# A change to a kernel

A Trainium2 kernel in raw Bass. Each change is traced through the code before it is run; then its result is given, and at the end why.

## The inputs

From the reference program:

~~~python
D_MODEL = 1024
BATCH = 1
SEQ = 256
DEPTH = 1
GRID_W = 64
CTX_LEN = 256
D_MIX = D_MODEL
D_FOURIER = D_MIX // 4
FOURIER_GROUPS = 4
D_FG = D_FOURIER // FOURIER_GROUPS
HEAD_DIM = 64
NA_HEADS = (D_MIX // 2) // HEAD_DIM
D_NA = NA_HEADS * HEAD_DIM
D_CONV = D_MIX - D_FOURIER - D_NA
CONV_WIDTH = 3
D_IN_PROJ = D_FOURIER + 3 * D_NA + 3 * D_CONV
NA_KH = 8
NA_KW = 16
NA_QB = 16
NA_KB = 32
N_GROUPS = 4
EXPERTS_PER_GROUP = 8
N_EXPERTS = N_GROUPS * EXPERTS_PER_GROUP
TOP_K = 2
D_EXPERT = 512
EPS = 1e-6
NEG_INF = -1e30
DEPTH_2 = 4
N_HEADS = D_MODEL // HEAD_DIM
SWA_KV_HEADS = max(1, N_HEADS // 8)
N_MIXERS = 3
SB_BLOCK = 128
MOBA_BLOCK = 256
MOBA_TOPK = 3
MOBA_QCHUNK = 16
SWA_WINDOW = 128
ROPE_THETA = 10000.0
D_FF = -(-8 * D_MODEL // (3 * 256)) * 256
_drawn_inputs = setup_inputs
def setup_inputs(seed=0):
    out = dict(first_inputs(seed))
    for name, value in second_inputs(seed + 1).items():
        if name != "x":
            out[name + "_2"] = value
    return out
def setup_inputs(seed=0):
    import zlib
    import numpy as np
    out = dict(_drawn_inputs(seed))
    spreads = {}
    factors = {'norm2': 2.68,
     'rpb': 8.0,
     'b_rg': 8.0,
     'b_re': 5.396,
     'norm_gain_2': 4.065,
     'moba_qk_gain_2': 8.0,
     'swa_qk_gain_2': 8.0,
     'swa_sinks_2': 200.0}
    for name, (base, spread) in spreads.items():
        noise = np.random.default_rng([zlib.crc32(name.encode()), seed]).standard_normal(out[name].shape)
        drawn = base * np.exp(spread * noise) if base else spread * noise
        out[name] = __import__('jax').numpy.asarray(drawn.astype(out[name].dtype))
    for name, factor in factors.items():
        out[name] = (out[name] * factor).astype(out[name].dtype)
    return out
~~~

## The kernel

This version passes the check below. Parts that the changes do not touch are left out, as marked.

~~~python
from contextlib import ExitStack
import numpy as np
import concourse.bass as bass
from concourse import mybir
F32 = mybir.dt.float32
F32R = mybir.dt.float32r
ALU = mybir.AluOpType
ACT = mybir.ActivationFunctionType
AX = mybir.AxisListType
P = 128
D = 1024
KT = D // P
# ... lines 13 to 27 left out
FT = DFF // P
GU = FT // 2
MODS = 6 * KT
RING = 3
SLOT = 4096
# ... lines 33 to 57 left out
PHASES = (
    [("ada_head", N_HEAD - 1, SLOT), ("mix", 2, SLOT), ("na", 3 * NA_PAIRS, SLOT), ("out_0", 2, SLOT), ("moe", 3 * E // 2, SLOT)]
    + [ph for i in range(LAYERS) for ph in
       (*((("kv", 1, 3 * KT * P), ("qs", 2, SLOT)) if KINDS[i] == "swa" else ((f"v_{i}", 2, SLOT), (f"qk_{i}", PAIRS // 2, SLOT))),
        (f"out_{i + 1}", 2, SLOT), (f"gu_{i}", GU, SLOT), (f"down_{i}", KT, FT * P))]
# ... lines 63 to 68 left out
def build(nc, ins, out):
    layers = range(LAYERS)
    ctx = ExitStack()
    with ctx:
# ... lines 73 to 86 left out
        xsq = sb("xsq", [P, KT, T])
        xn = sb("xn", [P, KT, T])
        hT = sb("hT", [P, KT, T])
# ... lines 90 to 115 left out
        bank = [ctx.enter_context(nc.psum_tensor(f"bank{i}", [P, 512], F32)) for i in range(8)]
        def cst(name, lo=0, n=None):
            a, b = CONST[name]
            return const[:, a + lo:(a + lo + n) if n else b]
        def vc(name, lo=0, n=None):
            a, b = VEC[name]
            return vec[:, a + lo:(a + lo + n) if n else b]
# ... lines 123 to 131 left out
        c2_spread = hT[:, :, :].rearrange("p k t -> p (k t)")[:, 0:D]
# ... lines 133 to 147 left out
        parts = (0, 7, 14, 18, FT)
        def split_views(ring, xsq, xn, hT, mixT, work, qk, qn, qr, vv):
            v = {"xsq": xsq, "hT": hT}
            v["whi"] = [(xn if f < 2 else mixT)[:, 4 * (f % 2):4 * (f % 2) + 4, :].rearrange("p a (b n) -> p (a b) n", n=P) for f in range(4)]
            v["whd"] = [b[:, 0:P * (hi - lo)] for b, lo, hi in zip(
                (flat(mixT)[:, 0:4 * T], flat(mixT)[:, 4 * T:], flat(vv), flat(work)[:, FT * T:]), parts, parts[1:])]
            v["hid_hi"] = [b[:, :].rearrange("p (t n) -> p t n", t=2) for b in (qk, qn, qr)] + [
                b[:, 2 * c:2 * c + 2, :] for b in (xn, hT) for c in range(4)]
            v["hid"] = flat(work)[:, 0:FT * T].rearrange("p (f t) -> p f t", f=FT)
            v["w_gu"] = lambda n, f: ring[n % RING][:, :].rearrange("p (k n) -> p k n", k=KT)[:, :, f * P:(f + 1) * P]
            v["w_piece"] = lambda n, f: ring[n % RING][:, f * KT * P:(f + 1) * KT * P]
            v["w_down"] = lambda n, f: ring[n % RING][:, parts[f] * P:parts[f + 1] * P]
            return v
        full = split_views(ring, xsq, xn, hT, mixT, work, qk, qn, qr, vv)
        part = split_views([as_parts(f"ring{s}", [P, SLOT]) for s in range(RING)],
                           *(as_parts(n, [P, KT, T]) for n in ("xsq", "xn", "hT", "mixT")), as_parts("work", [P, 3, 4 * 2 * T]),
                           *(as_parts(n, [P, 2 * T]) for n in ("qk", "qn", "qr")), as_parts("vv", [P, 4, P]))
        hid = full["hid"]
        acts = nc.alloc_sbuf_tensor_at("acts", [P, (offset["qr"] - offset["xsq"]) // 4 + 2 * T], F32R, offset=offset["xsq"])
        def tiles_at(name, n, at=0):
            at += (offset[name] - offset["xsq"]) // 4
            return acts[:, at:at + n * T].rearrange("p (k t) -> p k t", k=n)
        def both(a, b):
            first, second = (a, b) if a.offset < b.offset else (b, a)
            return bass.AP(a.tensor, first.offset, [a.ap[0], [second.offset - first.offset, 2], a.ap[-1]])
        part["xsq"], part["hT"], part["hid"] = tiles_at("xsq", KT), tiles_at("hT", KT), tiles_at("work", FT)
        part["hid_hi"] = [tiles_at(n, 2) for n in ("qk", "qn", "qr")] + [tiles_at(n, KT)[:, 2 * c:2 * c + 2, :] for n in ("xn", "hT") for c in range(4)]
# ... lines 175 to 177 left out
        w_out_hi = [t[:, :, :] for t in w_out_hi] + part["whi"][0:2]
# ... lines 179 to 187 left out
        xg = flat(xsq)[:, 0:KT * PACK * CAP].rearrange("p (k n) -> p k n", k=KT)
# ... lines 189 to 202 left out
        used = [sem(f"used{s}") for s in range(RING)]
# ... lines 204 to 239 left out
        w_hi, w_lo, h_hi, h_lo, f_hi, f_lo, tile_done = (
            sem(n) for n in ("w_hi", "w_lo", "h_hi", "h_lo", "f_hi", "f_lo", "tile_done"))
        ffn_silu, ffn_hid, gu_sum, half_added = sem("ffn_silu"), sem("ffn_hid"), sem("gu_sum"), sem("half_added")
# ... lines 243 to 246 left out
        def split_count(i, step, down=False):
            return (GU + KT) * i + (GU if down else 0) + step
        def wait_chunk(eng, n, r=0):
            eng.wait_ge(landed[n % RING], 16 * (n // RING + 1) + 16 * r)
        def wait_used(eng, n, r=0):
            eng.wait_ge(used[n % RING], n // RING + 1 + r)
        def steps(eng, lo, hi, body):
            rounds = (hi - lo) // RING
            if rounds >= 2:
                with eng.Fori(0, rounds) as r:
                    for s in range(RING):
                        body(lo + s, r)
            else:
                rounds = 0
            for step in range(lo + RING * rounds, hi):
# ... lines 262 to 264 left out
        def gu_sums(step, f):
            if step == 0 and f < 2:
                return gact[2][:, f, :]
            return gact[step % RING][:, f, :] if f < 2 else hid[:, 2 * step + f - 2, :]
        def halves_copied(i, step, f):
            return (4 * GU - 1) * i + 4 * step + f
        def gu_hi(step, f):
            if step == 0:
                return first_gu_hi[f] if f < 2 else w_out_hi[f - 2]
            return second_gu_hi[f] if step == 1 and f < 2 else part["whi"][f]
        def moe_branches(eng, expert, packed, before=None, last=None, rest=None):
# ... lines 276 to 369 left out
        w_pair_lo = [part["w_piece"](FIRST["na"], x) for x in range(3)]
        w_pair_hi = [part["whi"][0], part["whi"][1], w_out_hi[0]]
        ctx_tiles = nc.alloc_sbuf_tensor_at("ctx_parts", [P, 2, KT, T], F32R, offset=offset["ada_ring1"])
        x_parts, ctx_parts = (part["xsq"], part["hT"]), (ctx_tiles[:, 1, :, :], ctx_tiles[:, 0, :, :])
# ... lines 374 to 386 left out
        def _(sp):
# ... lines 388 to 394 left out
            for name, count, width in PHASES:
# ... lines 396 to 400 left out
                if name == "ada_head":
                    for step in range(count):
                        load(step, 0)
                        for dst, src, landed_in in between[step]:
                            sp.dma_start(dst, src).then_inc(landed_in, 16)
# ... lines 406 to 448 left out
                if name == "mix":
                    for dst, src, landed_in in behind:
                        sp.dma_start(dst, src).then_inc(landed_in, 16)
# ... lines 452 to 503 left out
        def _(pe):
            mm = nc.tensor.matmul
            def norm(e):
                b = norm_bank(e)
                for k in range(KT):
                    pe.wait_ge(sq_ready, tiles_before(e) + k + 1)
                    m = mm(b[:, 0:T], cst("ones"), xsq[:, k, :], start=k == 0, stop=k == KT - 1)
                m.then_inc(ssq_done, 1)
            def norm_of_sums(e):
                b = norm_bank(e)
                pe.wait_ge(sq_added, (KT - 2) * (e - 4))
                mm(b[:, 0:T], cst("ones"), xsq[:, 0, :], start=True, stop=False)
                pe.wait_ge(sq_ready, tiles_before(e) + KT)
                mm(b[:, 0:T], cst("ones"), xsq[:, KT - 1, :], start=False, stop=True).then_inc(ssq_done, 1)
            def norm_twice():
                pe.wait_ge(pool_made, 2)
                for k in range(KT):
                    pe.wait_ge(sq_ready, KT * 3 + k + 1)
                    a = mm(bank[3][:, 0:T], cst("ones"), xsq[:, k, :], start=k == 0, stop=k == KT - 1)
                    b = mm(bank[2][:, 0:T], norm_sq[:, k, :], xsq[:, k, :], start=k == 0, stop=k == KT - 1)
                a.then_inc(ssq_done, 1)
                b.then_inc(ssq_done, 1)
            def project(dst, w, lo, h, ready=None):
                for k in range(KT):
                    if ready is not None:
                        pe.wait_ge(h_ready, ready + k + 1)
                    m = mm(dst, w[:, k, lo:lo + P], h[:, k, :], start=k == 0, stop=k == KT - 1)
                return m
            def rows(dst, w, lo, n, h, t0=0, t1=TT, ready=None):
                for t in range(t0, t1):
                    for k in range(KT):
                        if ready is not None and t == t0:
                            pe.wait_ge(h_ready, ready + k + 1)
                        m = mm(dst[:, t, :], h[:, k, t * P:(t + 1) * P], w[:, k, lo:lo + n], start=k == 0, stop=k == KT - 1)
                return m
            def split_product(dst, w, x, start, stop, shared=False):
                for a, b in ((0, 0), (0, 1), (1, 0)):
                    m = mm(dst, w[a], x[b], start=start and (a, b) == (0, 0), stop=stop and a == 1, skip_group_check=shared)
                return m
            def wide_product(dst, w, x, start, stop):
# ... lines 544 to 550 stand in the diff
                return slot(n)[:, 0:KT * cols].rearrange("p (k n) -> p k n", k=KT)
            def spread_row():
                pe.wait_ge(pool_made, 3)
                pe.wait_ge(x_done, KT * 2 + 4)
                for c in range(2):
                    m = mm(bank[6 + c][:, :], cst("ones"), c2_spread[:, 512 * c:512 * (c + 1)], start=True, stop=True)
                m.then_inc(row_made, 1)
            def out_proj(i, last_output=None):
                for c in range(2):
                    n = FIRST[f"out_{i + 1}"] + c
                    for f in range(4):
                        if (c, f) == (1, 0):
                            pe.wait_ge(ada_taken, paired(i) + 1)
                        x = [(mix_hi[:, k, :], mix_lo[:, k, :]) for k in range(KT)]
                        hi_k, lo_k = ([t[:, k, :] for k in range(KT)] for t in (w_out_hi[f], part["w_gu"](n, f)))
                        if c == 0:
                            pe.wait_ge(attn_hi, out_splits(i) + f + 1)
                            for k in range(KT):
                                if (f, k) == (0, KT - 1):
                                    if last_output:
                                        last_output()
                                    pe.wait_ge(o_low, PAIRS * (i + 1))
                                high_product(bank[4 + f], hi_k[k], x[k], k == 0)
                        pe.wait_ge(attn_lo, out_splits(i) + 4 * c + f + 1)
                        for k in range(KT):
                            if c == 0:
                                m = low_product(bank[4 + f], lo_k[k], x[k], k == KT - 1)
                            else:
                                m = split_product(bank[f][:, 0:T], (hi_k[k], lo_k[k]), x[k], k == 0, k == KT - 1)
                        m.then_inc(y_done if f < 3 else used[n % RING], 1)
                        if (i, c, f) == (0, 1, 1):
                            spread_row()
            MIX_TILES = ((0, 0), (0, T), (2, 0), (2, T), (1, 0), (1, T), (6, 0), (7, 0))
            MIX_ORDER = (0, 1, 2, 3, 6, 7, 4, 5)
            def mix_out(d, k0, k1):
                c = d // 4
                n = FIRST["out_0"] + c
                b, at = MIX_TILES[d]
                cols = slice(d % 4 * P, (d % 4 + 1) * P)
                for step in range(k0, k1):
# ... lines 591 to 598 left out
                    m = split_product(bank[b][:, at:at + T], (w_hi_k, part["w_gu"](n, d % 4)[:, k, :]), (mixed_hi[k], mix_lo[:, k, :]),
# ... lines 600 to 611 left out
            def four_tiles(dst, c, w):
                for k in range(4):
                    for q in range(4):
                        kk = 4 * (q // 2) + k
                        m = mm(dst[32 * q:32 * q + 32, :], c[:, kk, :], w[:, kk, q % 2 * T:(q % 2 + 1) * T], start=k == 0, stop=k == 3)
                return m
            def ada(n, dst, r=0):
                wait_chunk(pe, n, r)
                four_tiles(dst, c_wide, chunk3(n, 512)).then_inc(used[n % RING], 1)
            def ada_columns(dst, row, c):
                out4 = dst.rearrange("p (h f c) -> p f h c", h=2, f=2)
# ... lines 623 to 625 left out
            def sum_rows(m, dst):
                pe.wait_ge(ada_sum, sums_before(m) + KT)
                for q in range(4):
                    r = mm(dst[32 * q:32 * q + 32, :], cst("ones", 0, 32), ada_buffer(m)[:, q * T:(q + 1) * T], start=True, stop=True)
                r.then_inc(ada_used, 1)
            def group_rows(g, place, lo=0, hi=GROUP):
                for c, m in enumerate(chunks_of(g)):
                    if not lo <= c < hi:
# ... lines 634 to 657 left out
            rows(bank[0][:, :].rearrange("p (t n) -> p t n", t=TT), chunk3(n, 512), 0, T, hT, ready=0).then_inc(mix_pe, 1)
            project(bank[1][:, 0:T], chunk3(n, 512), 256, hT)
            project(bank[1][:, T:2 * T], chunk3(n, 512), 384, hT).then_inc(used[n % RING], 1)
# ... lines 661 to 665 left out
            project(bank[2][:, 0:T], chunk3(n, 512), 0, hT)
            project(bank[2][:, T:2 * T], chunk3(n, 512), 128, hT).then_inc(mix_pe, 1)
            pe.wait_ge(rinv_ready, 2)
            project(bank[3][:, 0:T], chunk3(n, 512), 256, hT)
            project(bank[3][:, T:2 * T], chunk3(n, 512), 384, hT).then_inc(used[n % RING], 1)
# ... lines 671 to 678 left out
            def pair_project(dst, x, j, tokens, ready=None):
                pe.wait_ge(attn_lo, 3 * j + x + 1)
                lo = w_pair_lo[x].rearrange("p (k n) -> p k n", k=KT)
                for k in range(KT):
                    if ready is not None:
                        pe.wait_ge(h_lo, ready + k + 1)
                    m = split_product(dst, (w_pair_hi[x][:, k, :], lo[:, k, :]), tuple(t[:, k, :] for t in tokens), k == 0, k == KT - 1)
# ... lines 686 to 701 left out
            def na_pair(j, first, last):
# ... lines 703 to 720 left out
                if not last:
                    pair_project(bank[1][:, T:2 * T], 2, j, ctx_parts).then_inc(used[n0 % RING], 1)
                if last:
                    pe.wait_ge(na["v_ready"], j)
                    for lo in (0, 2):
                        for d in range(4, 6):
                            mix_out(d, lo, lo + 2)
# ... lines 728 to 754 left out
            for d in range(KT):
# ... lines 756 to 758 left out
                elif d % 4 == 3:
                    m.then_inc(used[(FIRST["out_0"] + d // 4) % RING], 1)
            norm(2)
            group_rows(0, "norm2", 0, 1)
            for k in range(KT):
                pe.wait_ge(h_ready, KT * 2 + k + 1)
                for t in range(TT):
                    m = mm(bank[0][:, t * (G + E):(t + 1) * (G + E)], hT[:, k, t * P:(t + 1) * P], wr[:, k, :],
                           start=(k, t) == (0, 0), stop=k == KT - 1, skip_group_check=True)
            m.then_inc(route_done, 1)
            for t in range(TT):
                for k in range(KT):
                    m = nc.tensor.transpose(bank[4 + 2 * t + k // 4][:, k % 4 * P:(k % 4 + 1) * P], hT[:, k, t * P:(t + 1) * P], cst("ident"))
# ... lines 772 to 789 left out
            def chunk_used(c, h):
                return ada_used if h else used[(n0 + c) % RING]
# ... lines 792 to 846 left out
            def expert(e, h, p):
                pe.wait_ge(comb_sel, e + 1)
                mm(bank[3][:, 0:T], cst("ones")[0:E, :], comb_e[:, 0:T], start=True, stop=True).then_inc(comb_bc, 1)
                w_gu = [expert_chunk(c, h, p).rearrange("p (k n) -> p k n", k=4) for c in range(2)]
                for f in range(FT_E):
                    if f == 3:
                        pe.wait_ge(moe_hid, 4 * e + 1)
                    for half in range(2):
                        for k in range(KT):
                            at = f * T + half * P
                            m = mm(bank[f % 3][:, half * T:(half + 1) * T], w_gu[k // 4][:, k % 4, at:at + P], hT[:, k, :],
# ... lines 858 to 862 left out
                for k in range(FT_E):
                    pe.wait_ge(moe_hid, 4 * e + k + 1)
                    for d in range(KT):
                        m = mm(bank[4 + d // 2][:, d % 2 * T:(d % 2 + 1) * T], w[:, k, d * P:(d + 1) * P], hid[:, k, :],
# ... lines 867 to 878 left out
            def rest():
                norm_twice()
                for i in layers:
# ... lines 882 to 888 left out
                    def sb_values(c):
                        for kk in range(4):
                            p = 4 * c + kk
                            hi = piece_hi[p % 3].rearrange("p (k n) -> p k n", k=2)
                            lo = part["w_piece"](piece_chunk(i, p), kk).rearrange("p (k n) -> p k n", k=2)
                            pe.wait_ge(attn_lo, piece_splits(i) + p + 1)
                            for k in range(2):
# ... lines 896 to 898 left out
                                for t in range(TT):
                                    m = split_product(bank[(1, 4)[c] + t][:, :],
                                                      tuple(part[x][:, at, t * P:(t + 1) * P] for x in ("xsq", "hT")),
                                                      (hi[:, k, :], lo[:, k, :]), at == 0, at == KT - 1)
                            m.then_inc(piece_used if kk < 3 else used[piece_chunk(i, p) % RING], 1)
                    def sb_queries(j):
                        for f in range(2):
                            p = V_PIECES + 2 * j + f
                            hi = piece_hi[p % 3].rearrange("p (k n) -> p k n", k=KT)
                            lo = part["w_piece"](piece_chunk(i, p), p % 4).rearrange("p (k n) -> p k n", k=KT)
                            pe.wait_ge(attn_lo, piece_splits(i) + p + 1)
                            for k in range(KT):
                                m = split_product(bank[0][:, f * T:(f + 1) * T], (hi[:, k, :], lo[:, k, :]),
                                                  (part["xsq"][:, k, :], part["hT"][:, k, :]), k == 0, k == KT - 1)
                            m.then_inc(piece_used if p % 4 < 3 else used[piece_chunk(i, p) % RING], 1)
# ... lines 914 to 965 left out
                    def moba_project(g, x, f):
                        p = V_PIECES + 4 * g + 2 * x + f
                        hi = piece_hi[p % 3].rearrange("p (k n) -> p k n", k=KT)
                        lo = part["w_piece"](piece_chunk(i, p), p % 4).rearrange("p (k n) -> p k n", k=KT)
# ... lines 970 to 974 left out
                        for k in range(KT):
                            m = split_product(bank[x][:, f * T:(f + 1) * T], (hi[:, k, :], lo[:, k, :]),
                                              (part["xsq"][:, k, :], part["hT"][:, k, :]), k == 0, k == KT - 1)
                        m.then_inc(piece_used if p % 4 < 3 else used[piece_chunk(i, p) % RING], 1)
# ... lines 979 to 1041 left out
                    def swa_keys():
# ... lines 1043 to 1045 left out
                        project(bank[0][:, 0:T], w, 0, hT, x0)
                        project(bank[0][:, T:2 * T], w, P, hT).then_inc(sw["k_proj"], 1)
                        rows(bank[1][:, 0:T].rearrange("p (t n) -> p t n", t=TT), w, 2 * P, P, hT).then_inc(used[n % RING], 1)
                        pe.wait_ge(sw["squared"], 1)
                        mm(bank[2][:, :], cst("headones"), xsq[:, 0:2, :], start=True, stop=True).then_inc(sf["ssum"], 1)
                    def swa_query(j, k0, k1):
# ... lines 1052 to 1055 left out
                        for k in range(k0, k1):
                            m = mm(bank[j % 2][:, 0:T], w[:, k, j % 4 * P:(j % 4 + 1) * P], hT[:, k, :], start=k == 0, stop=k == KT - 1)
                        if k1 == KT:
                            m.then_inc(used[n % RING] if j % 4 == 3 else sf["qk_proj"], 1)
                    def swa_square_sum(j):
                        pe.wait_ge(sw["squared"], j + 2)
                        mm(bank[2][:, 0:T], cst("headones"), xsq[:, 0, :], start=True, stop=True).then_inc(sf["ssum"], 1)
# ... lines 1063 to 1085 left out
                            for h in range(2):
                                m = mm(bank[3][64 * h:64 * h + 64, a:b], vv[:, kt, 64 * group(j):64 * group(j) + 64], probT_l[:, h, c:d],
                                       start=kt == 0, stop=kt == TT - 1, skip_group_check=True)
                        m.then_inc(sf["o_done"], 1)
                    def swa():
                        swa_keys()
                        swa_query(0, 0, KT)
                        pe.wait_ge(sf["qn_ready"], 2 * base + 1)
                        mm(bank[2][:, :], cst("rot"), qn[:, :], start=True, stop=True).then_inc(sf["rot"], 1)
                        pe.wait_ge(sw["sin_ready"], 1)
                        swa_square_sum(0)
                        pe.wait_ge(sf["v_ready"], 1)
                        pe.wait_ge(sw["k_ready"], 1)
                        for j in range(1, PAIRS + 2):
                            if j < PAIRS:
                                swa_query(j, 0, KT // 2)
                            if j <= PAIRS:
                                swa_rotate(j - 1)
                            if j >= 3:
                                swa_values(j - 3)
                            if j < PAIRS:
                                swa_query(j, KT // 2, KT)
                            if j <= PAIRS:
                                swa_scores(j - 1)
                            if j == PAIRS + 1:
                                group_rows(paired(i), "pairs", 1)
                            if j >= 2:
                                swa_turn(j - 2)
                            if j == PAIRS:
                                group_rows(paired(i), "pairs", 0, 1)
                            if j < PAIRS:
                                swa_square_sum(j)
                    if KINDS[i] == "swa":
                        swa()
                    elif KINDS[i] == "sb":
                        sb()
                    else:
                        moba()
                    pe.wait_ge(o_low, PAIRS * (i + 1) - 1)
                    out_proj(i, {"sb": lambda: sb_output(PAIRS - 1), "swa": lambda: swa_values(PAIRS - 1), "moba": lambda: moba_output(PAIRS - 1)}[KINDS[i]])
# ... lines 1126 to 1140 stand in the diff
                        for k in range(KT):
                            for half in range(2):
                                mm(bank[0][:, 0:2], first_w(0, k)[half], shift_parts[:, k, :], start=(k, half) == (0, 0), stop=(k, half) == (KT - 1, 1))
                    def gained_gate():
                        pe.wait_ge(x_done, KT * (2 + 2 * i) + 5)
                        pe.wait_ge(w_lo, 4 * split_count(i, 0) + 1)
                        for k in range(KT):
                            if k == KT // 2:
                                norm_of_sums(5 + 2 * i)
                            if k == KT - 1:
                                shift_product()
                            pe.wait_ge(h_lo, split_norms(i, True) + k + 1)
                            m = split_product(bank[5][:, 0:T], first_w(0, k), (gained_hi[:, k, :], gained_lo[:, k, :]), k == 0, k == KT - 1, True)
                        m.then_inc(tile_done, 1)
                    def first_gate_up():
                        pe.wait_ge(w_lo, 4 * split_count(i, 0) + 4)
                        for k in range(KT):
                            pe.wait_ge(h_lo, split_norms(i, True) + KT + k + 1)
                            for f in range(1, 4):
                                m = wide_product(bank[f], first_w(f, k), (part["xsq"][:, k, :], part["hT"][:, k, :]), k == 0, k == KT - 1)
                                if k == KT - 1:
                                    m.then_inc(tile_done if f < 3 else used[n0 % RING], 1)
                    gained_gate()
                    first_gate_up()
                    for step in range(1, GU):
                        gate_up(step)
                    n1 = FIRST[f"down_{i}"]
                    def down(step, r):
                        n = n1 + step
# ... lines 1170 to 1195 stand in the diff
        @block.scalar
        def _(act):
            A = nc.scalar.activation
            def copy(o, i):
                return nc.scalar.copy(o, i)
            def log_exp_tables():
                nc.scalar.preload_act_table_set("natural_log_exp_and_others")
            def silu_tables():
                nc.scalar.preload_act_table(ACT.Silu)
            def norm(e, src, ready, out_t, g, shift, between=None, high=None, early=None, middle=None, mods=2):
                for k in range(KT):
                    if k == KT - 2 and early:
                        early()
                    if ready:
                        act.wait_ge(ready[0], ready[1] + (k + 1) * ready[2])
                    A(xsq[:, k, :], src[:, k, :], ACT.Square).then_inc(sq_ready, 1)
                if between:
                    between()
                act.wait_ge(ssq_done, e + 1)
                A(lnms, norm_bank(e)[:, 0:T], ACT.Ln, scale=1.0 / D, bias=cst("eps")).then_inc(ln_ms, 1)
                act.wait_ge(ln_ms, e + 1)
                A(rinv[:, :], lnms, ACT.Exp, scale=-0.5).then_inc(rinv_ready, 1)
                act.wait_ge(mods_ready, mods)
                for k in range(KT):
                    act.wait_ge(xn_ready, tiles_before(e) + k + 1)
                    if k == 2 and middle:
                        middle()
                    if high is not None:
                        A(part["xsq"][:, k, :], xn[:, k, :], ACT.Identity, bias=shift(k)).then_inc(h_hi, 1)
                    else:
                        A(out_t[:, k, :], xn[:, k, :], ACT.Identity, scale=g(k), bias=shift(k)).then_inc(h_ready, 1)
            act.wait_ge(loaded, 16)
            A(c_wide[:, :, :].rearrange("p k (r c) -> p k r c", c=2),
              vc("c").rearrange("p (k c) -> p k c", c=2).unsqueeze(2).broadcast_to([P, KT, 16, 2]), ACT.Silu).then_inc(silu_done, 1)
            A(c2_wide[:, :, :], vc("c2").unsqueeze(2).broadcast_to([P, KT, 32]), ACT.Silu)
            log_exp_tables()
            def group_out(g, place):
                act.wait_ge(ada_used, ada_place(chunks_of(g)[-1]) + 1)
                act.wait_ge(halves_landed, 64 * g)
                for c in range(len(chunks_of(g))):
# ... lines 1236 to 1239 left out
            def scol(t, lo):
                return lambda k: t[:, lo + k:lo + k + 1]
            def squares(src):
                for k in range(KT):
                    A(xsq[:, k, :], src[:, k, :], ACT.Square).then_inc(sq_ready, 1)
# ... lines 1245 to 1249 left out
            def modulated(e, dst, g, shift):
                for k in range(KT):
                    act.wait_ge(xn_ready, KT * e + k + 1)
                    A(dst[:, k, :], xn[:, k, :], ACT.Identity, scale=g(k), bias=shift(k)).then_inc(h_ready, 1)
# ... lines 1254 to 1257 left out
            modulated(0, hT, gcol(0), scol(mod, 0))
# ... lines 1259 to 1280 left out
            for k in range(KT):
                copy(x_parts[0][:, k, :], hT[:, k, :]).then_inc(h_hi, 1)
# ... lines 1283 to 1362 left out
            norm(2, xT, (x_done, 0, 1), hT, gcol(2), scol(mod, 3 * KT))
# ... lines 1364 to 1409 left out
            for k in range(KT):
# ... lines 1411 to 1413 left out
                A(xsq[:, k, :], xT[:, k, :], ACT.Square).then_inc(sq_ready, 1)
# ... lines 1415 to 1423 left out
            for k in range(KT):
                act.wait_ge(xn_ready, KT * 3 + k + 1)
                A(part["xsq"][:, k, :], xn[:, k, :], ACT.Identity, bias=mod[:, k:k + 1]).then_inc(h_hi, 1)
            for i in layers:
                if i > 0:
# ... lines 1429 to 1432 left out
                    norm(4 + 2 * i, xT, (x_done, KT * (1 + 2 * i), 1), hT, gcol(0), scol(mods(i), 0), high=split_h or None, early=early if split_h else None,
                         middle=(lambda: cast_piece(i, 2)) if split_h else None, mods=3 + 2 * i)
                base = epoch(i)
                def cast_out(c, f):
# ... lines 1437 to 1439 left out
                    copy(w_out_hi[f], full["w_gu"](n, f)).then_inc(attn_hi, 1)
# ... lines 1441 to 1552 left out
                def swa_inverse(n, cols, dst_ln, dst):
# ... lines 1554 to 1556 left out
                    A(dst, dst_ln, ACT.Exp, scale=-0.5).then_inc(sf["rinv"], 1)
                def swa_raw(j):
# ... lines 1559 to 1563 left out
                    A(xsq[:, 0, :], bank[j % 2][:, 0:T], ACT.Square).then_inc(sw["squared"], 1)
# ... lines 1565 to 1572 left out
                def swa():
                    act.wait_ge(sw["k_proj"], 1)
                    copy(k_raw, bank[0][:, :])
                    A(xsq[:, 0:2, :], pair_of(bank[0]), ACT.Square).then_inc(sw["squared"], 1)
                    swa_inverse(1, pair_of(bank[2]), xn[:, 0:2, :], xn[:, 2:4, :])
                    swa_raw(0)
                    swa_inverse(2, bank[2][:, 0:T], xn[:, 0, :], xn[:, 2, :])
                    for j in range(1, PAIRS + 3):
                        if j == PAIRS + 1:
                            cast_out(0, 0)
                        if j >= 3:
                            act.wait_ge(sf["o_done"], base + j - 2)
                            copy(mix_hi[:, j - 3, :], bank[3][:, 0:T]).then_inc(sf["o_ready"], 1)
                        if j == PAIRS + 1:
                            cast_out(0, 1)
                        if j < PAIRS:
                            swa_raw(j)
                        if 2 <= j < PAIRS + 2:
                            act.wait_ge(sf["t_done"], base + j - 1)
                            copy(probT_l[:, 0, 0:TRI], bank[6][:, 0:TRI]).then_inc(sf["pt_act"], 1)
                        if j < PAIRS:
                            swa_inverse(j + 2, bank[2][:, 0:T], xn[:, 0, :], xn[:, 2, :])
                        if j <= PAIRS:
                            swa_exp(j - 1)
                    cast_out(0, 2)
                    cast_out(0, 3)
                if KINDS[i] == "swa":
                    swa()
                elif KINDS[i] == "sb":
                    sb()
                else:
                    moba()
                group_out(paired(i), "pairs")
                n0 = FIRST[f"gu_{i}"]
                n1 = FIRST[f"down_{i}"]
                def split(step, r, f, down=False):
                    n = (n1 if down else n0) + step
                    if down and step == 0 and f < 2:
                        if f == 0:
                            act.wait_ge(tile_done, 3 * split_count(i, GU))
                        else:
                            wait_used(act, n - 1)
                    elif not down and step == 0:
                        act.wait_ge(y_done, 3 + 6 * i + (f + 2 if f > 1 else 1))
                    elif not down and step == 1:
# ... lines 1618 to 1623 stand in the diff
                        act.wait_ge(h_lo, split_norms(i, True) + 2 * KT)
                    copy(part["whd"][f] if down else gu_hi(step, f), (full["w_down"] if down else full["w_gu"])(n, f)).then_inc(w_hi, 1)
                def half(step, f):
                    if f < 3:
                        act.wait_ge(tile_done, 3 * split_count(i, step) + f + 1)
                    else:
                        wait_used(act, n0 + step)
                    copy(gu_sums(step, f), bank[f][:, T:2 * T]).then_inc(half_copied, 1)
                def silu(step):
                    act.wait_ge(gu_sum, 4 * (GU * i + step) + 2)
                    if step == 0:
                        wait_used(act, n0)
                        A(gact[0][:, 0, :], gu_sums(0, 0), ACT.Silu, bias=gate_shift)
                        A(gact[0][:, 1, :], gu_sums(0, 1), ACT.Silu).then_inc(ffn_silu, 1)
                    else:
                        A(gact[step % RING][:, :, :], gact[step % RING][:, :, :], ACT.Silu).then_inc(ffn_silu, 1)
                def gate_up(step):
                    wait_chunk(act, n0 + step)
                    if step == 1:
                        for f in range(4):
                            split(step, 0, f)
                        for f in range(1, 4):
                            half(0, f)
                        silu(0)
                        return
                    for f in range(4):
                        half(step - 1, f)
                        if f == 2:
                            silu(step - 1)
                        split(step, 0, f)
                def square(k):
                    act.wait_ge(x_done, KT * (2 + 2 * i) + k + 1)
                    A(xsq[:, k, :], xT[:, k, :], ACT.Square).then_inc(sq_ready, 1)
                def gained(k):
                    A(gained_hi[:, k, :], xT[:, k, :], ACT.Identity, scale=gain[:, 2, k:k + 1]).then_inc(h_hi, 1)
                shift2 = mods(i)[:, 3 * KT:4 * KT]
                for f in range(4):
                    if f < 3:
                        act.wait_ge(y_done, 3 + 6 * i + f + 1)
                    else:
# ... lines 1664 to 1685 left out
                for k in range(KT):
                    act.wait_ge(xn_ready, tiles_before(5 + 2 * i) + k + 1)
                    A(part["xsq"][:, k, :], xn[:, k, :], ACT.Identity, bias=shift2[:, k:k + 1]).then_inc(h_hi, 1)
# ... lines 1689 to 1693 left out
                for step in range(1, GU):
                    gate_up(step)
                def hidden(p):
                    act.wait_ge(ffn_hid, GU * i + p + 1)
                    copy(part["hid_hi"][p], hid[:, 2 * p:2 * p + 2, :]).then_inc(f_hi, 1)
                for p in range(3):
                    half(GU - 1, p)
                    if p == 2:
                        silu(GU - 1)
# ... lines 1703 to 1705 left out
                half(GU - 1, 3)
                if i + 1 in layers:
                    log_exp_tables()
                for p in range(3, GU):
# ... lines 1710 to 1715 left out
                def down(step, r):
# ... lines 1717 to 1719 left out
                steps(act, 1, KT, down)
        @block.vector
        def _(dve):
# ... lines 1723 to 1739 left out
            def split_tiles(before, mod, shift, scaled, middle=None):
                for k in range(3):
                    scaled(k).then_inc(xn_ready, 1)
                for k in range(KT):
                    dve.wait_ge(h_hi, before + k + 1)
                    V.scalar_tensor_tensor(part["hT"][:, k, :], xn[:, k, :], mod[:, shift + k:shift + k + 1], part["xsq"][:, k, :].bitcast(F32),
# ... lines 1746 to 1764 left out
            def add_squares(e, k0, k1):
                for k in range(k0, k1):
# ... lines 1767 to 1769 left out
                    V.tensor_tensor(xsq[:, 0, :], xsq[:, 0, :], xsq[:, k, :], ALU.add).then_inc(sq_added, 1)
# ... lines 1771 to 1807 left out
            for k in range(KT):
                V.tensor_tensor(x_parts[1][:, k, :], hT[:, k, :], x_parts[0][:, k, :].bitcast(F32), ALU.subtract).then_inc(h_lo, 1)
# ... lines 1810 to 1819 left out
            def low_out(c, step):
                p = OUT_PIECES[step]
                dve.wait_ge(attn_hi, 3 * NA_PAIRS + 4 * c + step + 1)
                V.tensor_tensor(part["w_piece"](FIRST["out_0"] + c, p), full["w_piece"](FIRST["out_0"] + c, p), out_hi[c][p].bitcast(F32),
                                ALU.subtract).then_inc(attn_lo, 1)
            def low_mixed(j):
                if j == 2:
                    for k, hi, done in ((0, first_hi, 2), (6, conv_hi, 3)):
                        dve.wait_ge(h_hi, 2 * KT + done)
                        V.tensor_tensor(mix_lo[:, k:k + 2, :], mixT[:, k:k + 2, :], hi.bitcast(F32), ALU.subtract).then_inc(h_lo, 1)
# ... lines 1830 to 1834 left out
            def ada_dots(j, q0, q1):
                for q in range(q0, q1):
# ... lines 1837 to 1841 left out
                    if q % 4 == 3:
                        m.then_inc(used[n % RING], 1)
# ... lines 1844 to 1851 left out
                    V.tensor_reduce(stat[:, 0, :], soft[:, :, :], AX.X, ALU.max).then_inc(na["step"], 1)
# ... lines 1853 to 1902 left out
            def take_mods(g):
                chunks = chunks_of(g)
                i, lo, n = chunks[0] // 12, 4 * (chunks[0] % 12), 4 * len(chunks)
                mod = mods(i)
                dve.wait_ge(halves_landed, 64 * (g + 1))
                V.tensor_tensor(mod[:, lo:lo + n], halves[:, 0, 0:n], halves[:, 1, 0:n], ALU.add).then_inc(halves_sum, 1)
                dve.wait_ge(halves_sum, g + 1)
                V.tensor_tensor(mod[:, lo:lo + n], mod[:, lo:lo + n], vc("b_ada2", MODS * i + lo, n), ALU.add).then_inc(mods_taken, 1)
# ... lines 1911 to 2021 left out
            def expert(e, h, p):
                V.tensor_scalar(comb_e[:, :], combT[:, :], const[0:E, bass.ds(CONST["ident"][0] + e, 1)], None,
                                ALU.mult).then_inc(comb_sel, 1)
                for f in range(FT_E):
# ... lines 2026 to 2034 left out
                    V.tensor_tensor(hid[:, f, :], gact[f % 3][:, 1, :], bank[3][:, 0:T], ALU.mult).then_inc(moe_hid, 1)
# ... lines 2036 to 2043 left out
            def low_piece(i, p):
                dve.wait_ge(attn_hi, piece_splits(i) + p + 1)
                n = piece_chunk(i, p)
                V.tensor_tensor(part["w_piece"](n, p % 4), full["w_piece"](n, p % 4), piece_hi[p % 3].bitcast(F32), ALU.subtract).then_inc(attn_lo, 1)
# ... lines 2048 to 2059 left out
            for i in layers:
# ... lines 2061 to 2065 left out
                def low_out(c, f):
                    n = FIRST[f"out_{i + 1}"] + c
                    dve.wait_ge(attn_hi, out_splits(i) + 4 * c + f + 1)
                    V.tensor_tensor(part["w_gu"](n, f), full["w_gu"](n, f), w_out_hi[f][:, :, :].bitcast(F32),
# ... lines 2070 to 2129 left out
                def moba_rope(g, x):
# ... lines 2131 to 2138 left out
                    for table, dst in (("sin", four_sin), ("cos", four_norm)):
                        V.tensor_tensor(dst.rearrange("p (c n) -> p c n", c=2), four_norm.rearrange("p (c n) -> p c n", c=2),
# ... lines 2141 to 2287 left out
                def split(step, r, f, down=False):
                    dve.wait_ge(w_hi, 4 * split_count(i, step, down) + f + 1 + 4 * RING * r)
                    n = FIRST[f"down_{i}" if down else f"gu_{i}"] + step
                    if down:
                        m = V.tensor_tensor(part["w_down"](n, f), full["w_down"](n, f), part["whd"][f].bitcast(F32), ALU.subtract)
                    else:
                        m = V.tensor_tensor(part["w_gu"](n, f), full["w_gu"](n, f), gu_hi(step, f).bitcast(F32), ALU.subtract)
                    m.then_inc(w_lo, 1)
                def add_half(step, f):
                    dve.wait_ge(half_copied, halves_copied(i, step, f))
                    V.tensor_tensor(gu_sums(step, f), bank[f][:, 0:T], gu_sums(step, f), ALU.add).then_inc(gu_sum, 1)
                def product(step):
                    dve.wait_ge(ffn_silu, GU * i + step + 1)
                    dve.wait_ge(gu_sum, 4 * (GU * i + step + 1))
                    two = hid[:, 2 * step:2 * step + 2, :]
                    V.tensor_tensor(two, gact[step % RING][:, :, :], two, ALU.mult).then_inc(ffn_hid, 1)
# ... lines 2304 to 2311 left out
                def scale_gate():
                    dve.wait_ge(tile_done, 3 * split_count(i, 0) + 1)
                    V.tensor_reduce(gate_shift, bank[0][:, 0:2], AX.X, ALU.add)
                    V.tensor_tensor(gact[2][:, 0, :], bank[5][:, 0:T], rinv[:, :], ALU.mult).then_inc(gu_sum, 1)
# ... lines 2316 to 2340 left out
                for step in range(1, GU):
                    gate_up(step)
                    if i + 1 in layers:
                        dots(i + 1, DOTS * (step - 1) // (GU - 1), DOTS * step // (GU - 1))
                def hidden(p):
                    dve.wait_ge(f_hi, GU * i + p + 1)
                    two = slice(2 * p, 2 * p + 2)
                    V.tensor_tensor(part["hid"][:, two, :], hid[:, two, :], part["hid_hi"][p].bitcast(F32), ALU.subtract).then_inc(f_lo, 1)
                for p in range(3):
                    add_half(GU - 1, p)
                    hidden(p)
                add_half(GU - 1, 3)
                split(0, 0, 0, True)
                product(GU - 1)
                for p in range(3, GU):
# ... lines 2356 to 2370 left out
                def down(step, r):
# ... lines 2372 to 2375 left out
                for step in range(1, KT):
                    down(step, 0)
# ... lines 2378 to 2389 left out
def constants():
# ... lines 2391 to 2398 left out
    lo = i[d < half]
    rot[lo + half, lo] = -1.0
    rot[lo, lo + half] = 1.0
# ... lines 2402 to 2438 left out
def by_row(w, lo, n):
    return w[:, lo:lo + n].reshape(-1, P, n).transpose(1, 0, 2)
def lay_out(a):
# ... lines 2442 to 2472 left out
    o["moe"] = np.stack([x for e in range(E) for x in (
        *np.split(np.concatenate([by_row(f[n][0, e], P * q, P) for q in range(FT_E) for n in ("w_gate", "w_up")], 2).reshape(P, -1), 2, 1),
        by_row(f["w_down"][0, e], 0, D).reshape(P, -1))])
# ... lines 2476 to 2479 left out
    for i, kind in enumerate(KINDS):
# ... lines 2481 to 2492 left out
        o[f"gu_{i}"] = np.stack([np.concatenate([by_row(g_, 256 * n, 256), by_row(u_, 256 * n, 256)], 2) for n in range(GU)])
# ... lines 2494 to 2510 left out
~~~

## The check

Each version is built for the chip and then run in the instruction-level simulator with its race detector on. The run must end, and the outputs must be finite and agree with the reference within bounds. A version can fail by a data race, a semaphore race, a deadlock, NaN or inf, wrong values, a read of memory that it has not written, or a refusal by the build. The simulator fills memory that was never written with NaN and refuses most reads of bytes that still belong to an earlier tile. The race detector takes semaphore waits and drains, with what follows from them, as order. Queue order serves between TensorE's matmuls and transposes, except in the row-tile case below; on another engine it does not order a compute instruction's write after an earlier compute instruction's read, whatever the distance. It also counts as data races, when nothing orders them, two engines on one PSUM bank and 32-partition quadrant, reads included; two matmuls from different row tiles of one tiling mode into one bank and quadrant; and two Pool instructions in which different Q7 cores both read or both write the same 16 partitions, the cores being counted from each operand's start partition. A wait on an engine's compute instruction covers its earlier compute instructions. Most reads of SBUF or PSUM bytes last written under another tensor's name are refused, padding included.

## Change 1, to the kernel above

~~~diff
--- before.py
+++ after.py
@@ -544,7 +544,7 @@
                 high_product(dst, w[0], x, start)
                 return low_product(dst, w[1], x, stop)
             def high_product(dst, w, x, start):
-                mm(dst[:, :], w, both(*x), start=start, stop=False)
+                return mm(dst[:, :], w, both(*x), start=start, stop=False)
             def low_product(dst, w, x, stop):
                 return mm(dst[:, 0:T], w, x[0], start=False, stop=stop)
             def chunk3(n, cols):
@@ -1126,15 +1126,17 @@
                     n0 = FIRST[f"gu_{i}"]
                     def gate_up(step):
                         n = n0 + step
-                        for f in range(4):
-                            pe.wait_ge(gu_sum, 4 * (GU * i + step - 1) + f + 1)
-                            pe.wait_ge(w_hi, 4 * split_count(i, step) + f + 1)
-                            for k in range(KT):
-                                high_product(bank[f], gu_hi(step, f)[:, k, :], (part["xsq"][:, k, :], part["hT"][:, k, :]), k == 0)
-                            pe.wait_ge(w_lo, 4 * split_count(i, step) + f + 1)
-                            for k in range(KT):
-                                m = low_product(bank[f], part["w_gu"](n, f)[:, k, :], (part["xsq"][:, k, :], part["hT"][:, k, :]), k == KT - 1)
-                            m.then_inc(tile_done if f < 3 else used[n % RING], 1)
+                        for two in ((0, 1), (2, 3)):
+                            for f in two:
+                                pe.wait_ge(gu_sum, 4 * (GU * i + step - 1) + f + 1)
+                                pe.wait_ge(w_hi, 4 * split_count(i, step) + f + 1)
+                                for k in range(KT):
+                                    high_product(bank[f], gu_hi(step, f)[:, k, :], (part["xsq"][:, k, :], part["hT"][:, k, :]), k == 0)
+                            for f in two:
+                                pe.wait_ge(w_lo, 4 * split_count(i, step) + f + 1)
+                                for k in range(KT):
+                                    m = low_product(bank[f], part["w_gu"](n, f)[:, k, :], (part["xsq"][:, k, :], part["hT"][:, k, :]), k == KT - 1)
+                                m.then_inc(tile_done if f < 3 else used[n % RING], 1)
                     def first_w(f, k):
                         return gu_hi(0, f)[:, k, :], part["w_gu"](n0, f)[:, k, :]
                     def shift_product():
@@ -1170,26 +1172,31 @@
                         if step >= RING - 1:
                             pe.wait_ge(x_done, KT * (3 + 2 * i) + step - (RING - 1) + RING * r)
                         b = bank[5 + step % RING]
-                        for f in range(4):
-                            def operands(k):
-                                at = (k - parts[f]) * P
-                                return (part["whd"][f][:, at:at + P], part["w_down"](n, f)[:, at:at + P],
-                                        (part["hid_hi"][k // 2][:, k % 2, :], part["hid"][:, k, :]))
-                            if step < KT - 1:
+                        def operands(f, k):
+                            at = (k - parts[f]) * P
+                            return (part["whd"][f][:, at:at + P], part["w_down"](n, f)[:, at:at + P],
+                                    (part["hid_hi"][k // 2][:, k % 2, :], part["hid"][:, k, :]))
+                        if step < KT - 1:
+                            for f in range(4):
                                 pe.wait_ge(w_hi, 4 * split_count(i, step, True) + f + 1 + 4 * RING * r)
                                 for k in range(parts[f], parts[f + 1]):
                                     if step == 0:
                                         pe.wait_ge(f_lo, GU * i + k // 2 + 1)
-                                    hi, lo, x = operands(k)
-                                    high_product(b, hi, x, k == 0)
+                                    hi, lo, x = operands(f, k)
+                                    m = high_product(b, hi, x, k == 0)
+                                if f < 3:
+                                    m.then_inc(tile_done, 1)
+                        for f in range(4):
                             pe.wait_ge(w_lo, 4 * split_count(i, step, True) + f + 1 + 4 * RING * r)
                             for k in range(parts[f], parts[f + 1]):
-                                hi, lo, x = operands(k)
+                                hi, lo, x = operands(f, k)
                                 if step < KT - 1:
                                     m = low_product(b, lo, x, k == FT - 1)
                                 else:
                                     m = split_product(b[:, 0:T], (hi, lo), x, k == 0, k == FT - 1)
-                            m.then_inc(tile_done if f < 3 else used[n % RING], 1)
+                            if step == KT - 1 and f < 3:
+                                m.then_inc(tile_done, 1)
+                        m.then_inc(used[n % RING], 1)
                     for step in range(KT):
                         down(step, 0)
             moe_branches(pe, expert, packed, turn_comb, lambda: group_rows(0, "turn", 3, 4), rest)
@@ -1618,6 +1625,8 @@
                         wait_used(act, n0 - 1)
                     elif f < 3:
                         act.wait_ge(tile_done, 3 * split_count(i, step - 1, down) + f + 1 + 3 * RING * r)
+                        if down:
+                            act.wait_ge(w_lo, 4 * split_count(i, step - 1, True) + f + 1 + 4 * RING * r)
                     else:
                         wait_used(act, n - 1, r)
                     if not down and step == 2 and f < 2:
~~~

### Trace

1. Hunks in order.
 - `high_product` now returns its matmul. No buffer changes.
 - PE `gate_up`: the f loop becomes pairs (0,1), (2,3). Both highs of a pair come first, then both lows. It touches banks 0..3, `gu_sum`, `w_hi`, `w_lo`, `tile_done`, `used`, `gu_hi` and `part["w_gu"]`.
 - PE `down`: for steps below KT-1 all four highs run first and `tile_done` moves to the last high of f=0..2. The lows follow, with one `used` after them. The last step keeps `split_product` with `tile_done` per f. It touches banks 5..7, `whd`, `w_down`, `hid_hi`, `hid` and `f_lo`.
 - ACT `split`: with `down` and f<3, a second wait on `w_lo`.

2. Constants: D_FF = 11·256 = 2816, so FT = 22, GU = 11, KT = 8. `split_count` is 19i + step, plus 11 for down. `parts` is (0, 7, 14, 18, 22).

3. `high_product` return. `wide_product` ignores it and still returns `low_product`; `out_proj` ignores it too. In `down`, `m = high_product(b, hi, x, k == 0)` is now a real instruction, so `m.then_inc(tile_done, 1)` has an operand. Closed.

4. `gate_up`, PSUM. Question: can the high of f=1 write bank 1 before the previous step's readers finish? At i=0, step=2, f=1 PE waits `gu_sum` ≥ 4·1+2 = 6. That count comes from `add_half(1, 1)`, which reads bank 1 on DVE after `half_copied`, and ACT's `half` reads bank 1 before that increment. Both readers are covered. For f=3 at step 10, `gu_sum` ≥ 4·9+4 = 40 covers bank 3 in the same way. Each f keeps its own wait in front of its first write.

5. `gate_up`, accumulation. Two groups are open at once, in banks 0 and 1. The Trainium skill's PSUM page makes `first_mm` clear bits in the one 2 KiB bank it writes, so the start in bank 1 leaves bank 0's bits alone. The highs write all 512 columns; the lows add to columns 0:T with `start=False`. Each bank still sees its high start first and its low stop last. `first_gate_up` already holds three such groups open.

6. `gate_up`, deadlock. Question: does anything needed by the high of f=1 wait for the low of f=0 in the same step? `w_hi` for (step, 1) comes from ACT `split(step, 0, 1)`, which waits `tile_done` ≥ 3·split_count(step-1)+2, the previous step. Before it on ACT stand `half(step-1, 0)`, `split(step, 0, 0)` and `half(step-1, 1)`, all on previous-step counts. `silu(step-1)` at f=2 waits `gu_sum` ≥ 4·(GU·i+step-1)+2, also previous. `add_half` and `split` on DVE wait only `half_copied` and `w_hi`. For step 1, ACT makes all four splits after `wait_used(act, n0 - 1)`, then `half(0, f)`, which needs step 0 only. DVE's own `gate_up` body is left out, but none of its printed helpers waits on PE's current step. No cycle shows.

7. `gate_up`, buffer reuse. `split(step+1, f)` overwrites `whi[f]` after `tile_done` for (step, f), still on the low. PE's low waited `w_lo` for f, so DVE's read of `gu_hi` is covered transitively, and the earlier high is covered by the skill's statement that matmuls start and complete in program order. For f=3, `used` carries the same. The `tile_done` order stays f=0, 1, 2, and `used` still comes last. Closed.

8. `down`, counts. Steps 0..6: three increments on highs, one `used` after the lows. Step 7: `if step == KT - 1 and f < 3` gives three, then `used` once. So `tile_done` still rises by 3 per step and `used` by 1. Step 7's low loop takes `split_product` with start at k=0 and stop at k=21.

9. `down`, reuse of `whd[f]`. Question: with `tile_done` moved ahead of the lows, may ACT overwrite `whd[f]` too early? Its readers are PE's highs and DVE's `split`, which computes `full["w_down"]` minus `part["whd"][f]`. PE's lows read only `part["w_down"](n, f)` and `hid_hi`. The increment on the last high of f covers PE. The high no longer implies that DVE has read, since only `w_hi` precedes it. The new line `act.wait_ge(w_lo, 4 * split_count(i, step - 1, True) + f + 1 + 4 * RING * r)` supplies that.
 At i=0, step 1, f=0: `tile_done` ≥ 34 and `w_lo` ≥ 45. DVE has made 44 `w_lo` increments for the 11 gate steps, so 45 is exactly `split(0, 0, 0, True)`. At step 1, f=2: `w_lo` ≥ 47, the third. For f=3, `wait_used` follows all lows, each of which waited `w_lo`. Closed.

10. The ACT loop. `steps(act, 1, KT, down)` has (8-1)//3 = 2 rounds, steps 1..6, then step 7. In round r=1 with step 1 (really step 4), `w_lo` ≥ 45+12 = 57 = 4·(11+3)+1, the f=0 split of step 3. The step-0 call with f=2 takes the same branch: `w_lo` ≥ 4·(11-1)+3 = 43, a count from gate step 10 and reachable before any down work. Step 0 with f=0 or 1 takes the first branch. The remainder's call line is left out; the existing `tile_done` term shares the same r.

11. Semaphore race on `w_lo`. The printed increment is on one engine, DVE, in program order; the threshold is monotone and no clear is printed. One more waiter changes nothing.

12. `down` step 0, deadlock. PE now needs `w_hi` for f=0..3 and `f_lo` up to 11 before any low. ACT's step-0 splits wait only gate counts, `tile_done` 33 and `used` of the last gate chunk. `hidden(p)` waits `ffn_hid`, and DVE's `hidden` waits `f_hi`. None needs a down increment. ACT's `down(1)` comes after the loop over `range(3, GU)`. The interleaving lines are left out, but the helpers' waits point backwards.

13. Later down steps, deadlock. `w_hi` for (s, 3) needs `used` of step s-1, issued before PE enters s. The new `w_lo` wait needs DVE to split s-1, which follows `w_hi` of s-1 already made. `x_done` is untouched: step 3 on bank 5 needs the base count plus 1, the result of step 0. DVE's `down` body is left out; its `split` waits `w_hi` alone.

14. Ring and PSUM in `down`. `used` sits on the very last low, so SP's reload still follows every PE read of the slot; ACT's and DVE's reads precede through `w_hi` and `w_lo`. The group in bank 5+step%3 opens at the high k=0 and closes at the low k=21, with no second start inside. `operands(f, k)` indexes `at = (k - parts[f]) * P`; k=21, f=3 gives 384:512, the last tile of `whd[3]`. Only the fp32 addition order changes.

15. Weighing. No fault was met. The riskiest new access is ACT's early overwrite of `whd[f]` while lows run and DVE may still be subtracting; the added `w_lo` wait closes it. What remains open is the omitted interleaving in DVE's loops. The forecast is a pass.

Verdict before the run: it passes the check (chance of passing: 92 in 100).

### Result

The version passed the check. It also gave the right result on a Trainium2 chip.

## Why change 1 passed

A near version failed with a data race:

~~~text
RaceCondition: Single-core race (core 0)
WRITE(mixT_parts_59) without proper synchronization with prior op READ(mixT_parts_59) which is DVE instruction #754, but this WRITE is only synchronized with DVE instructions through #753.
Prior Instruction I-24087 : DVE TensorTensor wait:S[w_hi]>=49 out=[dt.float32r@ring0_parts_53_set:[[4096, 128], [1, 896]]] in=[dt.float32@ring0_set:[[4096, 128], [1, 896]], dt.float32@mixT_parts_59_set:[[2048, 128], [1, 896]]] op=AluOpType.subtract  update:S[w_lo]++1
[cut]
~~~

From that version to this one:

~~~diff
--- before.py
+++ after.py
@@ -1626,4 +1626,6 @@
                     elif f < 3:
                         act.wait_ge(tile_done, 3 * split_count(i, step - 1, down) + f + 1 + 3 * RING * r)
+                        if down:
+                            act.wait_ge(w_lo, 4 * split_count(i, step - 1, True) + f + 1 + 4 * RING * r)
                     else:
                         wait_used(act, n - 1, r)
~~~

The weak place is the high-part buffer `whd[f]` in the down projection. Two engines read it: PE's highs, and DVE's `split`, which subtracts `part["whd"][f].bitcast(F32)` from the full weights. ACT overwrites it for the next step. Before the change, `tile_done` stood on the last low of f. PE had by then waited `w_lo` for that f, so the count also covered DVE's read. Now `m.then_inc(tile_done, 1)` follows the highs, which wait `w_hi` but not that `w_lo`. The added `act.wait_ge(w_lo, 4 * split_count(i, step - 1, True) + f + 1 + 4 * RING * r)` names DVE's subtraction directly.

The near version lacks only that wait. Its message names the DVE subtract with `S[w_hi]>=49`, which is 4·12+1: layer 0, down step 1, f=0, reading 896 columns of `mixT_parts_59`. The unnamed write is likely ACT's `copy` for step 2, f=0. The added wait there is `w_lo` ≥ 49, the count that subtract makes. Step 1's own write to `whd[0]` was already covered: at step 0 PE's f=0 highs wait `f_lo` ≥ 4, whose fourth increment follows DVE's `split(0, 0, 0, True)`.

The deciding rule, that a compute instruction's write must be ordered after another engine's earlier read of the same bytes by semaphore waits and drains, with what follows from them, comes from the check and the message.

The trace in hindsight. The forecast was right. Step 9 decided it: it asked who still reads `whd[f]` once `tile_done` moves, and closed on the added `w_lo` wait. The near version's race confirms that risk.

Step 9 is false in "since only `w_hi` precedes it". At step 0 the highs also wait `f_lo`, up to 4 for f=0, which covers DVE's first down split; from step 2 `x_done` is waited too.

Steps 6, 10, 12 and 13 rested partly on left-out lines: DVE's `gate_up` and `down` bodies, the remainder call of `steps`, and the loops over `range(3, GU)`. The pass settles the deadlock doubts there for the simulator, and the reported chip run gave the right result.

To carry over. When a completion count moves to an earlier instruction, check which other engine's read of a buffer the old count covered through the waits before it, and that the overwriter still has a wait that covers that read, directly or through another engine's waits.
